# A change to a kernel

A Trainium2 kernel in Tile. Each change is traced through the code before it is run; then its result is given, and at the end why.

## The inputs

From the reference program:

~~~python
D_MODEL = 1024
BATCH = 1
SEQ = 256
DEPTH = 2
HEAD_DIM = 64
GRID_W = 64
Q_BLOCK = 128
EPS = 1e-6
NEG_BIG = -1e30
F_MIN = 1e-6
A_HEADS = 6
A_KV_HEADS = 2
ROPE_THETA = 10000.0
B_HEADS = 4
B_KEY_DIM = 64
B_CHUNK = 64
C_HEADS = 6
C_KV_HEADS = 2
C_BRANCHES = ((128, 1), (512, 4), (2048, 16))
D_FF = 2816
CONV_W = 3
A_W = A_HEADS * HEAD_DIM
B_W = B_HEADS * HEAD_DIM
B_K = B_HEADS * B_KEY_DIM
C_W = C_HEADS * HEAD_DIM
MIX_W = A_W + B_W + C_W
SPLITS = (A_W, A_KV_HEADS * HEAD_DIM, A_KV_HEADS * HEAD_DIM,
          B_K, B_K, B_K, B_W, B_W,
          C_W, C_KV_HEADS * HEAD_DIM, C_KV_HEADS * HEAD_DIM)
IN_W = sum(SPLITS)
CONV_CH = 512
CONV_K = 3
FOX_HEADS = 8
FOX_WIDTH = FOX_HEADS * HEAD_DIM
EVEN_IN = 3 * CONV_CH + 3 * FOX_WIDTH + FOX_HEADS
NSA_GROUPS = 4
NSA_HPG = 4
NSA_HEADS = NSA_GROUPS * NSA_HPG
NSA_WIDTH = NSA_HEADS * HEAD_DIM
NSA_KV = NSA_GROUPS * HEAD_DIM
CMP_LEN = 32
CMP_STRIDE = 16
SLC_LEN = 64
SLC_TOPN = 16
WINDOW = 512
SLC_QCHUNK = 16
def setup_inputs(seed=0):
    out = dict(first_inputs(seed))
    for name, value in second_inputs(seed + 1).items():
        if name != "x":
            out[name + "_2"] = value
    return out
def setup_inputs(seed=0):
    import zlib
    import numpy as np
    out = dict(_drawn_inputs(seed))
    spreads = {}
    factors = {'norm_g': 4.089,
     'a_q_norm': 8.0,
     'a_k_norm': 8.0,
     'b_out_norm': 8.0,
     'c_q_norm': 8.0,
     'c_k_norm': 8.0,
     'conv_b': 5.767,
     'ada_b_2': 5.015,
     'norm_g_2': 2.739,
     'even_q_g_2': 56.248,
     'even_k_g_2': 56.525,
     'odd_b_gate_2': 64.0,
     'odd_q_g_2': 47.817,
     'odd_k_g_2': 43.206,
     'odd_cmp_pos_2': 50.295,
     'rel_table_2': 26.28,
     'even_b_f_2': 30.912,
     'odd_cmp_w1_2': 3.312,
     'odd_cmp_w2_2': 2.738,
     'peer_w_q_2': 3.102,
     'peer_keys_2': 3.149,
     'peer_u_2': 3.807,
     'peer_v_2': 3.122}
    for name, (base, spread) in spreads.items():
        noise = np.random.default_rng([zlib.crc32(name.encode()), seed]).standard_normal(out[name].shape)
        drawn = base * np.exp(spread * noise) if base else spread * noise
        out[name] = jnp.asarray(drawn.astype(out[name].dtype))
    for name, factor in factors.items():
        out[name] = (out[name] * factor).astype(out[name].dtype)
    return out
~~~

## The kernel

This version passes the check below. Parts that the changes do not touch are left out, as marked.

~~~python
from contextlib import ExitStack
import math
import numpy as np
import concourse.bass as bass
import concourse.tile as tile
from concourse import mybir
from concourse.masks import make_identity
F32 = mybir.dt.float32
F32R = mybir.dt.float32r
BF16 = mybir.dt.bfloat16
I32 = mybir.dt.int32
U32 = mybir.dt.uint32
U8 = mybir.dt.uint8
AF = mybir.ActivationFunctionType
OP = mybir.AluOpType
AX = mybir.AxisListType
PSUM = bass.MemoryType.PSUM
S = 256
D = 1024
NCH = 8
EPS = 1e-6
NEG = -1e30
NFF = 22
NE = 128
NH = 112
J_TOP = 72
J_W0 = 38
EARLY = 4
BANKS = [(3, 1), (5, 0)] * 2 + [(3, 1), (5, 0)] * 2
WBUFS = [(5, 4), (8, 6), (5, 4), (8, 6), (5, 4), (4, 3), (5, 4), (4, 3)]
PACE = [1.2, 0.55, 1.2, 0.55, 1.0, 0.0, 0.0, 0.0]
def _blocks(w):
    K, N = w.shape
    return np.ascontiguousarray(
        w.reshape(K // 128, 128, N // 128, 128).transpose(2, 1, 0, 3)
    ).reshape(N // 128, 128, (K // 128) * 128)
def _rows(w, per):
    K, N = w.shape
    return np.ascontiguousarray(
        w.reshape(K // 128 // per, per, 128, N).transpose(0, 2, 1, 3)
    ).reshape(K // 128 // per, 128, per * N)
def _cols(v):
    return v.reshape(-1, 128).T
def _hd(w, o, h):
    return w[:, o + 64 * h : o + 64 * h + 64]
def _dup(g):
    return np.concatenate([g, g])[:, None]
def _pad(v):
    out = np.zeros((128, 1), np.float32)
    out[: v.shape[0], 0] = v
    return out
def _first_w_in(w):
    parts = []
    for h in range(4):
        parts += [_hd(w, 896, h), _hd(w, 1152, h)]
    parts += [w[:, 640:896], w[:, 1664:1920]]
    for c in range(3):
        parts += [_hd(w, 0, c), _hd(w, 0, 3 + c)]
    parts += [w[:, 384:512]]
    for c in range(3):
        parts += [_hd(w, 1920, c), _hd(w, 1920, 3 + c)]
    parts += [w[:, 2304:2432]]
    v = np.concatenate([w[:, 512:640], w[:, 1408:1664], w[:, 2432:2560]], axis=1)
    return _blocks(np.concatenate(parts, axis=1)), _rows(v, 2)
def _first_w_out(w):
# ... lines 66 to 69 left out
    parts.append(w[384:640])
# ... lines 71 to 76 left out
def _even_w_in(w):
    parts = [w[:, 1536:2048], w[:, 2048:2560]]
    for j in range(4):
        for o in (512, 1024, 0):
            parts.append(w[:, o + j * 128 : o + j * 128 + 128])
# ... lines 82 to 87 left out
def _odd_w_in(w):
    parts = [w[:, 1024:1280], w[:, 1280:1536], w[:, 1536:1792], w[:, 2048:2304]]
    for h in _NSA_HEADS:
        parts.append(_hd(w, 0, h))
# ... lines 92 to 99 left out
def _vectors(i):
    cols = []
    at = [0]
    def put(name, a):
        a = np.ascontiguousarray(a, dtype=np.float32)
        assert a.shape[0] == 128
        VEC[name] = (at[0], a.shape[1])
        at[0] += a.shape[1]
        cols.append(a)
# ... lines 109 to 121 left out
    VEC["split"] = (at[0], 0)
    for l in range(2):
# ... lines 124 to 126 left out
        if l == 0:
            VEC["split"] = (VEC["split"][0], at[0])
# ... lines 129 to 140 left out
def _constants():
    c = {}
    sel = np.zeros((128, 12, 32), np.float32)
    for ch in range(12):
        sel[:64, ch, 2 * ch] = 1
        sel[64:, ch, 2 * ch + 1] = 1
    c["c_sel"] = sel.reshape(128, 384)
    c["c_selT"] = np.ascontiguousarray(sel.transpose(2, 1, 0)).reshape(32, 1536)
# ... lines 149 to 172 left out
    for lv in range(7):
        m = 1 << lv
        same = (a[:, None] // (2 * m)) == (a[None, :] // (2 * m))
        masks.append(same & ((a[:, None] // m) != (a[None, :] // m)))
# ... lines 177 to 185 left out
    oh = np.zeros((33, 384), np.float32)
    for k in range(384):
        if dist[k] >= 0:
            oh[bucket[k], k] = 1
        else:
            oh[32, k] = NEG
    c["c_rel"] = oh
# ... lines 193 to 199 left out
def _arrays(i):
# ... lines 201 to 204 left out
    for l in range(2):
        a[f"ada{l}"] = _ada(i["w_ada"][l])
        a[f"win{l}"], a[f"wv{l}"] = _first_w_in(i["w_in"][l])
        a[f"wout{l}"] = _first_w_out(i["w_out"][l])
        a[f"wup{l}"] = _ffn_up(i["w_up"][l])
        a[f"wdn{l}"] = _blocks(i["w_down"][l])
        a[f"ada{2 + l}"] = _ada(i["ada_w_2"][l])
        a[f"pwq{l}"] = _blocks(i["peer_w_q_2"][l])
        keys = i["peer_keys_2"][l]
        kt = np.zeros((128, 256), np.float32)
        kt[:64, :128] = keys[0].T
        kt[64:, 128:] = keys[1].T
        a[f"pk{l}"] = kt
        u = i["peer_u_2"][l].reshape(128, 128, 8, 128)
        a[f"pu{l}"] = np.ascontiguousarray(u.transpose(1, 3, 2, 0)).reshape(128, 128, 1024)
        a[f"pv{l}"] = np.ascontiguousarray(i["peer_v_2"][l].reshape(128, 128, 1024).transpose(1, 0, 2))
    a["ewin"], a["ewv"], a["ewf"] = _even_w_in(i["even_w_in_2"][0])
    a["ewout"] = _blocks(i["even_w_out_2"][0])
    a["owin"], a["owv"], a["owg"] = _odd_w_in(i["odd_w_in_2"][0])
    a["owout"] = _odd_w_out(i["odd_w_out_2"][0])
    w1 = i["odd_cmp_w1_2"][0].reshape(2, 16, 128, 64)
    a["ocw1"] = np.ascontiguousarray(w1.transpose(2, 0, 1, 3)).reshape(128, 2048)
    a["ocw2"] = np.ascontiguousarray(i["odd_cmp_w2_2"][0].transpose(1, 0, 2)).reshape(64, 128)
    a["rel"] = i["rel_table_2"]
    a["vecs"] = _vectors(i)
    a.update(_constants())
    return {k: np.ascontiguousarray(v) for k, v in a.items()}
class Prog:
    def __init__(self, tc, A, out, first=0, last=8):
        self.tc, self.nc, self.A, self.out = tc, tc.nc, A, out
        self.first, self.last = first, last
# ... lines 236 to 241 stand in the diff
        kw = {}
        if space is not None:
            kw["space"] = space
        if side is not None:
            kw["side"] = side
        return self.tc.tile_pool(name=name, bufs=bufs, reuse_waits="tile", **kw)
    def vec(self, name, k=None):
        o, n = VEC[name]
        o -= self.vec0
        return self.vecs[:, o : o + n] if k is None else self.vecs[:, o + k : o + k + 1]
    def background(self):
        self.due += self.pace
# ... lines 254 to 259 stand in the diff
        if (l // 2, self.wn) not in self.csil:
            t = self.csp.tile([128, 1024], F32, name="csil", tag="csil", bufs=1)
            nc.sync.dma_start(t, self.A[f"c{l // 2 + 1}"].to_broadcast([128, 1024]))
            nc.scalar.activation(t, t, AF.Silu)
            self.csil[l // 2, self.wn] = t
        if o == 0:
            self.mods[l] = self.cp.tile([128, 48], F32, name=f"mod{l}")
        raw = self.load(self.A[f"ada{l}"][o], [128, 1024])
        nc.vector.tensor_tensor_reduce(
            out=raw, in0=raw, in1=self.csil[l // 2, self.wn], scale=1.0, scalar=0.0,
            op0=OP.mult, op1=OP.add, accum_out=self.mods[l][:, o : o + 1])
    def need(self, l, k):
        while self.ada and self.ada[0] < (l, 8 * k + 8):
            self.ada_step()
    def split(self, raw, shape, tag="w"):
        nc = self.nc
        hi = self.wp.tile(shape, F32R, name="whi", tag="whi", bufs=self.wbufs[1])
        lo = self.wp.tile(shape, F32R, name="wlo", tag="wlo", bufs=self.wbufs[1])
        nc.scalar.copy(hi, raw)
        nc.vector.tensor_sub(lo, raw, hi)
        return hi, lo
    def weights(self, es, raw, parts):
        self.wn += 1
        self.wbufs = (raw, parts)
        self.wp = self.csp = es.enter_context(self.pool(name=f"wts{self.wn}", bufs=2))
    def load(self, src, shape):
        raw = self.wp.tile(shape, F32, name="raw", tag="raw", bufs=self.wbufs[0])
        self.nc.sync.dma_start(raw, src)
        return raw
    def psum(self, es, mm, att=0):
        self.pn = getattr(self, "pn", 0) + 1
        self.mm = es.enter_context(self.pool(name=f"mm{self.pn}", bufs=mm, space=PSUM))
        if att:
            self.at = es.enter_context(self.pool(name=f"at{self.pn}", bufs=att, space=PSUM))
    def bank(self):
        return self.mm.tile([128, 512], F32, name="mm", tag="mm")
    def bank2(self):
        return self.bank().rearrange("p (a b)->p a b", a=2)
    def behind(self, ins, prev):
        if prev is not None:
            self.tc.add_manual_dep(ins.ins, prev.ins.name,
                                   mybir.DependencyInfo(mybir.DependencyClass.NoSync, mybir.DependencyReason.DATA),
                                   reason="groups of one bank")
    def mm3(self, ps, w, x, start, stop):
        nc = self.nc
        (wh, wl), (xh, xl) = w, x
        a = nc.tensor.matmul(ps, wh, xh, start=start, stop=False)
        nc.tensor.matmul(ps, wh, xl, start=False, stop=False)
        return a, nc.tensor.matmul(ps, wl, xh, start=False, stop=stop)
    def gemm(self, w, blocks, x, consume, kc=8, early=False):
        blocks = list(blocks)
        if early and self.pre is not None:
            n = min(EARLY, len(blocks))
            self.gemm_early(w, blocks[:n], consume)
            blocks = blocks[n:]
        for b in blocks:
            p = self.bank()[:, 0:S]
            self.gemm_block(p, w, b, x, kc)
            consume(b, p)
    def gemm_block(self, p, w, b, x, kc):
        k = 0
        while k < kc:
            kn = min(8, kc - k)
            raw = self.load(w[b][:, k * 128 : (k + kn) * 128].rearrange("p (k n)->p k n", n=128), [128, kn, 128])
            wh, wl = self.split(raw, [128, kn, 128])
            for q in range(kn):
                self.mm3(p, (wh[:, q, :], wl[:, q, :]), (x[0][:, k + q, :], x[1][:, k + q, :]),
                         k + q == 0, k + q == kc - 1)
            k += kn
            self.background()
    def gemm_early(self, w, blocks, consume):
        nc = self.nc
        xa, y = self.pre
        for b in blocks:
            p = self.bank()
            self.gemm_block(p[:, 0 : S + 2], w, b, xa, 8)
            t = self.sq.tile([128, S + 2], F32, name="ev", tag="ev", bufs=2)
            nc.vector.tensor_mul(t[:, 0:S], p[:, 0:S], y)
            nc.scalar.copy(t[:, S : S + 2], p[:, S : S + 2])
            nc.scalar.activation(t[:, 0:S], t[:, 0:S], AF.Identity, bias=t[:, S : S + 1])
            consume(b, t[:, 0:S])
    def gemm_v(self, w, hi, lo, V):
        nc = self.nc
        ps = [self.bank() for _ in range(2)]
        for i in range(4):
            raw = self.load(w[i].rearrange("p (k n)->p k n", n=512), [128, 2, 512])
            wh, wl = self.split(raw, [128, 2, 512])
            for q in range(2):
                k = 2 * i + q
                for tb in range(2):
                    t = slice(tb * 128, tb * 128 + 128)
                    self.mm3r(ps[tb], (hi[:, k, t], lo[:, k, t]), (wh[:, q, :], wl[:, q, :]), k == 0, k == 7)
            self.background()
        for tb in range(2):
            nc.scalar.copy(V[:, tb, :], ps[tb])
    def mm3r(self, ps, w, x, start, stop):
        self.mm3(ps, w, x, start, stop)
    def rsqrt(self, pool, src, P, N, inv_n, tag):
        nc = self.nc
        t = pool.tile([128, 3, N], F32, name=tag, tag=tag)
        v, y, u = (t[:P, k, :] for k in range(3))
        nc.scalar.activation(y, src, AF.Abs_reciprocal_sqrt, bias=self.eps[:P, 0:1], scale=inv_n)
        nc.vector.tensor_scalar(out=v, in0=src, scalar1=inv_n, scalar2=EPS, op0=OP.mult, op1=OP.add)
        nc.vector.scalar_tensor_tensor(out=u, in0=y, scalar=-0.5, in1=y, op0=OP.mult, op1=OP.mult)
        nc.vector.tensor_mul(u, u, v)
        nc.vector.scalar_tensor_tensor(out=y, in0=u, scalar=1.5, in1=y, op0=OP.add, op1=OP.mult)
        return y
    def open_scratch(self):
        self.ns = ExitStack()
        self.nn = getattr(self, "nn", 0) + 1
        self.sq = self.ns.enter_context(self.pool(name=f"np{self.nn}", bufs=1, side="right"))
        self.pairs[1] = tuple(self.sq.tile([128, NCH, S + 2], F32R, name=f"pair1{c}") for c in "hl")
    def close_scratch(self):
        self.ns.close()
    def open_x(self, es, src):
        self.xn = getattr(self, "xn", 0) + 1
        xp = es.enter_context(self.pool(name=f"x{self.xn}", bufs=1, side="right"))
        self.X = xp.tile([128, NCH, S], F32, name="X")
        self.nc.scalar.dma_start(self.X, src.rearrange("p (c t)->p c t", c=NCH))
    def mod_part(self, l, k):
        nc = self.nc
        self.need(l, k)
        t = self.cp.tile([128, 8], F32, name=f"mp{l}{k}")
        nc.vector.tensor_add(t, self.mods[l][:, 8 * k : 8 * k + 8], self.vec(f"ada_b{l}")[:, 8 * k : 8 * k + 8])
        if k in (1, 4):
            nc.vector.scalar_tensor_tensor(out=t, in0=t, scalar=1.0, in1=self.vec(f"ng{l}{k // 4}"),
                                           op0=OP.add, op1=OP.mult)
# ... lines 387 to 390 left out
    def prepare(self, l, which):
# ... lines 392 to 398 left out
        ps = self.ssp.tile([128, 512], F32, name="ss", tag="ss")
        self.ahead = (a, b, ps[:, 0:S], (hi, lo))
    def square(self, c):
        nc = self.nc
        sq = self.sq.tile([128, S], F32, name="sq", tag="sq", bufs=2)
        nc.scalar.activation(sq, self.X[:, c, :], AF.Square)
        nc.tensor.matmul(self.ahead[2], self.ones, sq, start=(c == 0), stop=(c == NCH - 1))
    def norm(self, l, which):
        nc = self.nc
        first = self.ahead is None
        if first:
            a = self.mod_part(l, 1 + 3 * which)
            b = self.mod_part(l, 0 + 3 * which)
            ps = self.ssp.tile([128, 512], F32, name="ss", tag="ss")
# ... lines 413 to 415 left out
        a, b, ss, xa = self.ahead
        self.ahead = None
        y = self.rsqrt(self.sq, ss, 128, S, 1.0 / D, "rs")
        hi, lo = self.h = self.pair(1 - which)
        for c in range(NCH):
            t = self.sq.tile([128, S], F32, name="sq", tag="sq", bufs=2)
# ... lines 422 to 427 left out
    def residual(self, gate, nxt=None):
        nc = self.nc
        if nxt is not None:
            self.prepare(*nxt)
        def consume(b, p):
            x = self.X[:, b, :]
            nc.vector.scalar_tensor_tensor(out=x, in0=p, scalar=gate[:, b : b + 1], in1=x, op0=OP.mult, op1=OP.add)
            if nxt is not None:
# ... lines 436 to 440 left out
        return consume
    def selectors(self, pool, n, nh):
        self.sel = pool.tile([128, n, nh], F32, name="sel")
        self.selT = pool.tile([nh, n, 128], F32, name="selT")
        self.nc.scalar.dma_start(self.sel, self.A["c_sel"].rearrange("p (a b)->p a b", b=32)[:, 0:n, 0:nh])
        self.nc.scalar.dma_start(self.selT, self.A["c_selT"].rearrange("p (a b)->p a b", b=128)[0:nh, 0:n, :])
    def head_ss(self, nh):
        ps = self.ssp.tile([128, 512], F32, name="ss", tag="ss")
        return ps[:nh, 0:S]
    def head_bc(self, rstd, nh, c):
        ps = self.mi.tile([128, 512], F32, name="mi", tag="mi")
        self.nc.tensor.matmul(ps[:, 0:S], self.selT[:nh, c, :], rstd, start=True, stop=True)
        return ps[:, 0:S]
    def probs_T(self, pool, P0, P1, causal):
        nc = self.nc
        pt = self.mi.tile([128, 2, S], F32, name="mi", tag="mi")
        T = pool.tile([128, 2, S], F32, name="PT", tag="PT", bufs=2)
        nc.tensor.transpose(pt[:, 0, 0:128], P0[:, 0:128], self.ident)
        nc.tensor.transpose(pt[:, 0, 128:256], P1[:, 0:128], self.ident)
        if not causal:
            nc.tensor.transpose(pt[:, 1, 0:128], P0[:, 128:256], self.ident)
        nc.tensor.transpose(pt[:, 1, 128:256], P1[:, 128:256], self.ident)
        if causal:
            nc.scalar.copy(T.rearrange("p a b->p (a b)")[:, 0:256], pt.rearrange("p a b->p (a b)")[:, 0:256])
            nc.scalar.copy(T[:, 1, 128:256], pt[:, 1, 128:256])
        else:
            nc.scalar.copy(T, pt)
        return T
    def split_o(self, p, hi, lo, c):
        nc = self.nc
        nc.scalar.copy(hi[:, c, :], p)
        nc.vector.tensor_sub(lo[:, c, :], p, hi[:, c, :])
    def mixers(self, l):
        tc, nc, A = self.tc, self.nc, self.A
        self.norm(l, 0)
# ... lines 476 to 482 stand in the diff
            nc.scalar.dma_start(rope, A["c_rope"].rearrange("p (a b)->p a b", a=2))
            nc.scalar.dma_start(dil, A["c_dil"].rearrange("p (a b)->p a b", a=6))
            levf = wk.tile([128, 8, 128], F32, name="Kt", tag="Kt")
            nc.scalar.dma_start(levf, A["c_lev"].rearrange("p (a b)->p a b", a=8))
            nc.gpsimd.tensor_copy(lev, levf)
            f = big.tile([128, 4, S], F32, name="f")
            q = big.tile([128, 4, S], F32, name="q")
# ... lines 490 to 496 stand in the diff
                if b < 4:
                    nc.scalar.activation(f[:, b, :], p, AF.Sigmoid)
                elif b < 6:
                    for e in range(2):
                        h = 2 * (b - 4) + e
                        src = p[64 * e : 64 * e + 64, :]
                        nc.scalar.copy(q[0:64, h, :], src)
                        nc.vector.tensor_copy(q[64:128, h, :], src)
                elif b < 8:
                    nc.scalar.activation(g[:, b - 6, :], p, AF.Silu)
                else:
                    c = b - 8
                    s = (self.vec(f"aqg{l}") if c < 3 else self.vec(f"akg{l}") if c == 3 else
                         cg if c < 7 else self.vec(f"ckg{l}"))
# ... lines 511 to 538 stand in the diff
                        kT = qg[off : off + 64, q0 + 3, :]
                        sp = self.at.tile([128, 2, S], F32, name="s", tag="s")
                        Pm = wk.tile([128, 2, S], F32, name="P", tag="P")
                        st = wk.tile([128, 8], F32, name="st", tag="st")
                        for qb in range(2):
                            nc.tensor.matmul(sp[:, qb, :], qT[:, qb * 128 : qb * 128 + 128], kT, start=True, stop=True)
                        if mixer == 0:
                            nc.vector.tensor_reduce(out=st[:, 0:2], in_=sp, op=OP.max, axis=AX.X)
                            nc.vector.tensor_scalar(out=st[:, 2:4], in0=st[:, 0:2], scalar1=-0.125, scalar2=None, op0=OP.mult)
                            for qb in range(2):
                                nc.scalar.activation(Pm[:, qb, :], sp[:, qb, :], AF.Exp, bias=st[:, 2 + qb : 3 + qb],
                                                     scale=0.125, accum_out=st[:, 4 + qb : 5 + qb])
                        else:
                            for qb in range(2):
                                nc.vector.tensor_tensor_reduce(
                                    out=Pm[:, qb, :], in0=sp[:, qb, :], in1=dil[:, h, 128 - 128 * qb : 384 - 128 * qb],
                                    scale=1.0, scalar=NEG, op0=OP.add, op1=OP.max, accum_out=st[:, qb : qb + 1])
                            nc.vector.tensor_scalar(out=st[:, 2:4], in0=st[:, 0:2], scalar1=-1.0, scalar2=None, op0=OP.mult)
                            for qb in range(2):
                                nc.scalar.activation(Pm[:, qb, :], Pm[:, qb, :], AF.Exp, bias=st[:, 2 + qb : 3 + qb],
                                                     accum_out=st[:, 4 + qb : 5 + qb])
                        nc.vector.reciprocal(st[:, 6:8], st[:, 4:6])
                        for qb in range(2):
                            nc.vector.tensor_scalar(out=Pm[:, qb, :], in0=Pm[:, qb, :], scalar1=st[:, 6 + qb : 7 + qb],
                                                    scalar2=None, op0=OP.mult)
                        T = self.probs_T(wk, Pm[:, 0, :], Pm[:, 1, :], False)
                        for kb in range(2):
# ... lines 566 to 571 stand in the diff
        nc = self.nc
        lb, oml = self.lower[l]
        if l > 0:
            for h in range(4):
                nc.vector.tensor_scalar(out=f[:, h, :], in0=f[:, h, :], scalar1=oml[:, h : h + 1],
                                        scalar2=lb[:, h : h + 1], op0=OP.mult, op1=OP.add)
        nc.vector.tensor_scalar(out=f, in0=f, scalar1=1e-6, scalar2=None, op0=OP.max)
        lo_, up = slice(0, 64), slice(64, 128)
        pre = big.tile([128, 4, S], F32, name="pre")
        suf = big.tile([128, 4, S], F32, name="suf")
        tots = [big.tile([128, 1024], F32, name="tot0"), big.tile([128, 512], F32, name="tot1")]
        kg = wk.tile([128, 4, S], F32, name="Kt", tag="Kt")
        flat = lambda a: a.rearrange("p h t->p (h t)")
        nc.scalar.activation(tots[0], flat(f), AF.Ln)
        nc.vector.tensor_scalar(out=f, in0=f, scalar1=-1.0, scalar2=1.0, op0=OP.mult, op1=OP.add)
        nc.vector.tensor_scalar(out=kg, in0=f, scalar1=1.2e-38, scalar2=None, op0=OP.max)
        nc.scalar.activation(pre[up], kg[up], AF.Ln)
        nc.scalar.activation(suf[lo_], kg[lo_], AF.Ln)
        nc.scalar.copy(flat(pre)[lo_], tots[0][lo_])
        nc.scalar.copy(flat(suf)[up], tots[0][up])
        at = big.tile([128, 2, 4, S], F32, name="attn")
        nc.gpsimd.memset(at, 0.0)
        Qs = [big.tile([128, 4, S], F32, name=f"Qt{i}") for i in range(2)]
        for t in Qs:
            nc.gpsimd.memset(t, 0.0)
        def score(Kt, Qt, lv):
            for sb in range(2):
                t = slice(sb * 128, sb * 128 + 128)
                ps = self.mi.tile([128, 4, 128], F32, name="mi", tag="mi")
                for h in range(4):
                    nc.tensor.matmul(ps[:, h, :], Kt[:, h, t], Qt[:, h, t], start=True, stop=True)
# ... lines 603 to 608 stand in the diff
            tot = tots[lv % 2][:, 0 : 2 * nb].rearrange("p (b two)->p b two", two=2)
            G = wk.tile([128, nb, m], F32, name="G", tag="G")
            Qt = Qs[lv % 2]
            Kt = wk.tile([128, 4, S], F32, name="Kt", tag="Kt")
            nc.gpsimd.memset(half(Kt, 1)[lo_], 0.0)
            nc.gpsimd.memset(half(Kt, 0)[up], 0.0)
            nc.scalar.activation(G[lo_], half(pre, 1)[lo_], AF.Exp)
            nc.scalar.activation(G[up], half(suf, 0)[up], AF.Exp)
            nc.scalar.activation(half(Kt, 0)[lo_], half(suf, 0)[lo_], AF.Exp)
            nc.scalar.activation(half(Kt, 1)[up], half(pre, 1)[up], AF.Exp)
            nc.vector.tensor_mul(half(Qt, 1)[lo_], half(q, 1)[lo_], G[lo_])
            nc.vector.tensor_mul(half(Qt, 0)[up], half(q, 0)[up], G[up])
            if lv < 7:
                nc.vector.tensor_add(half(pre, 1), half(pre, 1), tot[:, :, 0:1].to_broadcast([128, nb, m]))
                nc.vector.tensor_add(half(suf, 0), half(suf, 0), tot[:, :, 1:2].to_broadcast([128, nb, m]))
                nc.vector.tensor_add(tots[(lv + 1) % 2][:, 0:nb].unsqueeze(2), tot[:, :, 0:1], tot[:, :, 1:2])
                score(Kt, Qt, lv + 1)
            else:
                for sb, r in ((0, lo_), (1, up)):
                    ts = slice(sb * 128, sb * 128 + 128)
                    tt = slice(128 - sb * 128, 256 - sb * 128)
                    ps = self.mi.tile([128, 4, 128], F32, name="mi", tag="mi")
# ... lines 631 to 637 stand in the diff
            for e in range(2):
                h = 2 * c + e
                for sb in range(2):
                    nc.tensor.matmul(o[64 * e : 64 * e + 64, :], V[:, sb, 128 + 64 * h : 192 + 64 * h], at[:, sb, h, :],
# ... lines 642 to 653 stand in the diff
    def ffn(self, l):
        tc, nc, A = self.tc, self.nc, self.A
        self.norm(l, 1)
        with ExitStack() as es:
            big = es.enter_context(self.pool(name=f"ffn{l}", bufs=1))
            wk = es.enter_context(self.pool(name=f"fwk{l}", bufs=2))
            ah = big.tile([128, NFF, S], F32R, name="ah")
            al = big.tile([128, NFF, S], F32R, name="al")
            cw = [self.vec(f"cw{l}{k}") for k in range(3)]
            cb = self.vec(f"cb{l}")
            ys = {}
            def consume(b, p):
                j, e = b // 2, b % 2
                k = j + NFF * e
                y = wk.tile([128, S], F32, name="y", tag=f"y{e}")
                nc.scalar.activation(y, p, AF.Identity, scale=cw[1][:, k : k + 1], bias=cb[:, k : k + 1])
                nc.vector.scalar_tensor_tensor(out=y[:, 1:S], in0=p[:, 0 : S - 1], scalar=cw[0][:, k : k + 1],
                                               in1=y[:, 1:S], op0=OP.mult, op1=OP.add)
                nc.vector.scalar_tensor_tensor(out=y[:, 0 : S - 1], in0=p[:, 1:S], scalar=cw[2][:, k : k + 1],
                                               in1=y[:, 0 : S - 1], op0=OP.mult, op1=OP.add)
                ys[e] = y
                if e == 1:
                    a = ys[0]
                    nc.scalar.activation(a, a, AF.Silu)
                    nc.vector.tensor_mul(y, y, a)
                    nc.scalar.copy(ah[:, j, :], y)
                    nc.vector.tensor_sub(al[:, j, :], y, ah[:, j, :])
            self.gemm(A[f"wup{l}"], range(2 * NFF), self.h, consume, early=True)
            gate = self.mod_part(l, 5)
            self.gemm(A[f"wdn{l}"], range(8), (ah, al), self.residual(gate, (l + 1, 0) if l + 1 < self.last / 2 else None), kc=NFF)
    def even(self):
        tc, nc, A = self.tc, self.nc, self.A
        l = 2
        self.norm(l, 0)
        with ExitStack() as es:
            big = es.enter_context(self.pool(name="ev", bufs=1))
            wk = es.enter_context(self.pool(name="evw", bufs=2))
            self.selectors(big, 12, 24)
# ... lines 692 to 695 left out
            qg = big.tile([128, 8, S], F32, name="qg")
            V = big.tile([128, 2, 512], F32, name="V")
            oh, ol = self.pair(0)
            qs = big.tile([128, 1], F32, name="qs")
            nc.vector.tensor_scalar(out=qs, in0=self.vec("eqg"), scalar1=0.125, scalar2=None, op0=OP.mult)
            ss = self.head_ss(16)
            cu = {}
            def consume(b, p):
                if b < 8:
                    sq = wk.tile([128, S], F32, name="hsq", tag="hsq")
                    nc.scalar.activation(sq, p, AF.Square)
                    nc.scalar.activation(qg[:, b, :], p, AF.Copy, scale=(qs if b < 4 else self.vec("ekg")))
                    nc.tensor.matmul(ss, self.sel[:, b, 0:16], sq, start=(b == 0), stop=(b == 7))
# ... lines 709 to 724 left out
                else:
                    y = cu[1]
                    nc.vector.tensor_mul(y, y, p)
                    nc.scalar.copy(oh[:, j, :], y)
                    nc.vector.tensor_sub(ol[:, j, :], y, oh[:, j, :])
            self.gemm(A["ewin"], range(8), self.h, consume, early=True)
            self.forget_gates(big, L2, R2)
            self.gemm_v(A["ewv"], *self.h, V)
            self.gemm(A["ewin"], range(8, 20), self.h, consume)
            rstd = self.rsqrt(big, ss, 16, S, 1.0 / 64, "rsh")
            for c in range(8):
                bc = self.head_bc(rstd, 16, c)
                nc.vector.tensor_mul(qg[:, c, :], qg[:, c, :], bc)
            for c in range(4):
                o = self.at.tile([128, S], F32, name="o", tag="o")
                for hf in range(2):
                    off = 64 * hf
                    h = 2 * c + hf
                    qT = qg[off : off + 64, c, :]
                    kT = qg[off : off + 64, 4 + c, :]
                    sp = self.at.tile([128, 2, S], F32, name="s", tag="s")
# ... lines 746 to 769 left out
                    nc.tensor.matmul(o[off : off + 64, :], V[:, 0, 64 * h : 64 * h + 64], T[:, 0, :], start=True, stop=False)
                    nc.tensor.matmul(o[off : off + 64, 128:256], V[:, 1, 64 * h : 64 * h + 64], T[:, 1, 128:256],
                                     start=False, stop=True)
                self.split_o(o, oh, ol, 4 + c)
            gate = self.mod_part(l, 2)
            self.gemm(A["ewout"], range(8), (oh, ol), self.residual(gate, (l, 1) if self.last > 5 else None))
    def forget_gates(self, big, L2, R2):
        nc, A = self.nc, self.A
# ... lines 778 to 811 left out
    def odd(self):
        tc, nc, A = self.tc, self.nc, self.A
        l = 3
        self.norm(l, 0)
        with ExitStack() as es:
            big = es.enter_context(self.pool(name="od", bufs=1))
            wk = es.enter_context(self.pool(name="odw", bufs=2))
            self.selectors(big, 12, 24)
# ... lines 820 to 825 left out
            ps = self.mi.tile([128, 512], F32, name="mi", tag="mi")
# ... lines 827 to 830 left out
            with self.pool(name="odfl", bufs=1) as fp:
                flip = fp.tile([128, 128], F32, name="flip")
                nc.scalar.dma_start(flip, A["c_flip"])
                for k in range(8):
# ... lines 835 to 837 left out
                    ps = self.mi.tile([128, 512], F32, name="mi", tag="mi")
# ... lines 839 to 850 left out
            qg = big.tile([128, 8, S], F32, name="qg")
            V = big.tile([128, 2, 512], F32, name="V")
            oh, ol = self.pair(0)
            qs = big.tile([128, 1], F32, name="qs")
            nc.vector.tensor_scalar(out=qs, in0=self.vec("oqg"), scalar1=0.125, scalar2=None, op0=OP.mult)
            ss = self.head_ss(24)
            dst = [(ks, 0, "okg1"), (ks, 1, "okg1"), (kw, 0, "okg2"), (kw, 1, "okg2")]
            def consume(b, p):
# ... lines 859 to 867 left out
                sq = wk.tile([128, S], F32, name="hsq", tag="hsq")
                nc.scalar.activation(sq, p, AF.Square)
# ... lines 870 to 872 left out
                else:
                    nc.scalar.activation(qg[:, n - 4, :], p, AF.Copy, scale=qs)
                nc.tensor.matmul(ss, self.sel[:, n, 0:24], sq, start=(n == 0), stop=(n == 11))
            self.gemm(A["owin"], range(16), self.h, consume, early=True)
# ... lines 877 to 888 left out
            ps = self.mi.tile([128, 512], F32, name="mi", tag="mi")
# ... lines 890 to 893 left out
            self.gemm_v(A["owv"], *self.h, V)
            vcx = big.tile([128, 4, 4, 64], F32, name="vcx")
            nc.gpsimd.memset(vcx, 0.0)
            for kv in range(2):
                ps = self.mi.tile([128, 512], F32, name="mi", tag="mi")
                hp = ps[0:64, 0:60]
                for c in range(16):
                    bl = wk.tile([128, 4, 15], F32, name="bl", tag="bl")
                    src = kk[kv][:, :, bass.DynSlice(2 * c, 15, step=16)]
# ... lines 903 to 908 left out
                if kv == 0:
                    p2 = self.mi.tile([128, 512], F32, name="mi", tag="mi")
# ... lines 911 to 915 left out
                    p3 = self.mi.tile([128, 512], F32, name="mi", tag="mi")
                    nc.tensor.matmul(p3[0:64, 0:64], self.ones[0:64, 0:64], sqp, start=True, stop=True)
                    rc = self.rsqrt(wk, p3[0:64, 0:64], 64, 64, 1.0 / 64, "rsc")
# ... lines 919 to 921 left out
                else:
                    for gi in range(4):
                        p2 = self.mi.tile([128, 512], F32, name="mi", tag="mi")
# ... lines 925 to 927 left out
            rstd = self.rsqrt(big, ss, 24, S, 1.0 / 64, "rsh")
            for n in range(12):
                bc = self.head_bc(rstd, 24, n)
                t = dst[n][0][:, dst[n][1], :] if n < 4 else qg[:, n - 4, :]
                nc.vector.tensor_mul(t, t, bc)
            ncm = (7, 15)
            for c8 in range(8):
                o = self.at.tile([128, S], F32, name="o", tag="o")
                for hf in range(2):
# ... lines 937 to 942 left out
                    qT = qg[r, c8, :]
# ... lines 944 to 948 left out
                    for qb in range(2):
# ... lines 950 to 952 left out
                        sa = self.at.tile([128, 2, S], F32, name="s", tag="s").rearrange("p a b->p (a b)")
                        nc.tensor.matmul(sa[:, 0:n], qT[:, t], ks[r, gc, 0:n], start=True, stop=True)
                        nc.tensor.matmul(sa[:, 256 : 256 + n], qT[:, t], kw[r, gc, 0:n], start=True, stop=True)
                        sc = self.mi.tile([128, 512], F32, name="mi", tag="mi")
                        nc.tensor.matmul(sc[:, 0:16], qT[:, t], kcn[r, gc, :], start=True, stop=True)
                        bias = strip[:, h, S - n :]
                        cb = strip[:, h, bass.DynSlice(159 - 128 * qb, nn, step=16)]
# ... lines 960 to 985 left out
                    pt = self.mi.tile([128, 2, S], F32, name="mi", tag="mi")
# ... lines 987 to 991 left out
                    for i, T in ((0, Ts), (1, Tw)):
                        vo = 256 * i + 64 * gi
                        nc.tensor.matmul(o[r, :], V[:, 0, vo : vo + 64], T[:, 0, :], start=False, stop=False)
                        nc.tensor.matmul(o[r, 128:256], V[:, 1, vo : vo + 64], T[:, 1, 128:256], start=False, stop=(i == 1))
                self.split_o(o, oh, ol, c8)
            gate = self.mod_part(l, 2)
            self.gemm(A["owout"], range(8), (oh, ol), self.residual(gate, (l, 1) if self.last > 7 else None))
    def peer(self, i):
        tc, nc, A = self.tc, self.nc, self.A
        l = 2 + i
        self.norm(l, 1)
        with ExitStack() as es:
            tail = es.enter_context(self.pool(name=f"pt{i}", bufs=1)).tile([128, NE - NH, S], F32, name="tail")
            q = tail[:, 0:8, :]
            def consume(b, p):
                nc.scalar.copy(q[:, b, :], p)
            self.gemm(A[f"pwq{i}"], range(8), self.h, consume, early=True)
# ... lines 1009 to 1013 left out
            wk = es2.enter_context(self.pool(name=f"pw{i}", bufs=1, side="right"))
# ... lines 1015 to 1018 left out
            def pieces(j0, j1):
                out = []
                if j0 < min(j1, NH):
                    out.append((H[:, j0 : min(j1, NH), :], j0, min(j1, NH)))
                if max(j0, NH) < j1:
                    out.append((tail[:, max(j0, NH) - NH : j1 - NH, :], max(j0, NH), j1))
# ... lines 1025 to 1030 left out
            def scatter(t0, n):
                ps = self.mi.tile([128, 4, 128], F32, name="mi", tag="mi")
# ... lines 1033 to 1049 left out
            for j in range(NE):
# ... lines 1051 to 1060 left out
                while tasks and spent < n_top * (j + 1) / J_TOP:
                    cost, task = tasks.pop(0)
# ... lines 1063 to 1072 left out
                while T < min(ready, S * (j - J_W0) / (NE - 2.0 - J_W0)):
                    scatter(T, j + 1 if j % 2 == 1 else j)
                    T += 4
            while T < S:
# ... lines 1077 to 1079 left out
            with ExitStack() as es3:
# ... lines 1081 to 1083 left out
                self.pace = 0.5
                acc = [self.bank2() for _ in range(4)]
                for j in range(NE):
# ... lines 1087 to 1099 left out
                    self.background()
                gate = self.mod_part(l, 5)
                self.sq = wk
# ... lines 1103 to 1105 left out
    def topk_tasks(self, i, big, wk, q, keys, ijg):
# ... lines 1107 to 1116 left out
        def heads(tb, h):
            def f():
                ps = self.mi.tile([128, 512], F32, name="mi", tag="mi")
# ... lines 1120 to 1155 left out
        def finish(tb):
# ... lines 1157 to 1162 left out
            ps = self.mi.tile([128, 512], F32, name="mi", tag="mi")
# ... lines 1164 to 1169 left out
        for tb in range(2):
            out += [(4.2, heads(tb, h)) for h in range(8)]
            out.append((1.0, lambda tb=tb: index(tb)))
            out += [(2.0, lambda p=p, hh=hh: lookup(p, hh)) for p in range(2) for hh in range(4)]
            out.append((0.8, lambda tb=tb: finish(tb)))
# ... lines 1175 to 1196 left out
    def build(self):
        tc, nc, A = self.tc, self.nc, self.A
        with ExitStack() as es:
            self.cp = es.enter_context(self.pool(name="const", bufs=1))
            self.mi = es.enter_context(self.pool(name="mi", bufs=2, space=PSUM))
            self.ssp = es.enter_context(self.pool(name="ss", bufs=1, space=PSUM))
# ... lines 1203 to 1225 left out
            for st in range(self.first, self.last):
                if vs is None or st == 4:
                    if vs is not None:
# ... lines 1229 to 1237 left out
                with ExitStack() as ws:
                    self.weights(ws, *WBUFS[st])
                    self.psum(ws, *BANKS[st])
                    self.pace = PACE[st]
# ... lines 1242 to 1254 left out
    A = {}
# ... lines 1256 to 1258 left out
        A[name] = nc.dram_tensor(n, a.shape, mybir.dt.from_np(a.dtype), kind="ExternalInput").ap()
# ... lines 1260 to 1266 left out
~~~

## The check

Each version is built for the chip and then run in the instruction-level simulator with its race detector on. The run must end, and the outputs must be finite and agree with the reference within bounds. A version can fail by a data race, a semaphore race, a deadlock, NaN or inf, wrong values, a read of memory that it has not written, or a refusal by the build. The simulator fills memory that was never written with NaN and refuses most reads of bytes that still belong to an earlier tile. Tile gives a tile its slot at its first write; tiles of one tag take their slots in the order in which the code first writes them, while other ready work may be reordered; a deadlock over slots is found when the kernel is built.

## Change 1, to the kernel above

~~~diff
--- before.py
+++ after.py
@@ -236,6 +236,7 @@
         self.wn = 0
         self.ada = []
         self.due, self.pace = 0.0, 0.0
+        self.side, self.turn, self.spin = [], 0.0, 0.0
         self.pre = None
         self.ahead = None
     def pool(self, name, bufs, space=None, side=None):
@@ -254,6 +255,25 @@
         while self.due >= 1.0 and self.ada:
             self.due -= 1.0
             self.ada_step()
+        self.turn += self.spin
+        while self.turn >= 1.0 and self.side:
+            self.turn -= 1.0
+            self.step()
+    def beside(self, gens, spin):
+        self.side += gens
+        self.turn, self.spin = 0.0, spin
+    def step(self):
+        g = self.side[0]
+        try:
+            next(g)
+        except StopIteration:
+            self.side.pop(0)
+    def drain(self):
+        while self.side:
+            n = len(self.side)
+            self.step()
+            if len(self.side) == n:
+                self.side.append(self.side.pop(0))
     def ada_step(self):
         nc = self.nc
         l, o = self.ada.pop(0)
@@ -476,7 +496,7 @@
         with ExitStack() as es:
             big = es.enter_context(self.pool(name=f"mix{l}", bufs=1))
             wk = es.enter_context(self.pool(name=f"mwk{l}", bufs=2))
-            self.selectors(big, 8, 16)
+            self.selectors(big, 4, 8)
             rope = big.tile([128, 2, S], F32, name="rope")
             dil = big.tile([128, 6, 384], F32, name="dil")
             lev = big.tile([128, 8, 128], U8, name="lev")
@@ -490,7 +510,7 @@
             g = big.tile([128, 2, S], F32, name="g")
             qg = big.tile([128, 8, S], F32, name="qg")
             V = big.tile([128, 2, 512], F32, name="V")
-            ss = self.head_ss(16)
+            ss = {}
             cg = big.tile([128, 1], F32, name="cg")
             nc.vector.tensor_scalar(out=cg, in0=self.vec(f"cqg{l}"), scalar1=0.125, scalar2=None, op0=OP.mult)
             def consume(b, p):
@@ -511,28 +531,31 @@
                     sq = wk.tile([128, S], F32, name="hsq", tag="hsq")
                     nc.scalar.activation(sq, p, AF.Square)
                     nc.scalar.activation(qg[:, c, :], p, AF.Copy, scale=s)
-                    nc.tensor.matmul(ss, self.sel[:, c, 0:16], sq, start=(c == 0), stop=(c == 7))
-            self.gemm(A[f"win{l}"], range(16), self.h, consume, early=True)
-            self.gemm_v(A[f"wv{l}"], *self.h, V)
+                    if c % 4 == 0:
+                        ss[c // 4] = self.head_ss(8)
+                    nc.tensor.matmul(ss[c // 4], self.sel[:, c % 4, :], sq, start=(c % 4 == 0), stop=(c % 4 == 3))
             oh, ol = self.pair(0)
-            rstd = self.rsqrt(wk, ss, 16, S, 1.0 / 64, "Kt")
-            swap = list(range(16, 32)) + list(range(16))
-            for c in range(8):
-                bc = self.head_bc(rstd, 16, c)
-                if c < 4:
-                    sh = wk.tile([128, S], F32, name="rsh", tag="rsh")
-                    nc.vector.stream_shuffle(sh, qg[:, c, :], swap)
-                    nc.gpsimd.tensor_mul(sh, sh, rope[:, 1, :])
-                    nc.vector.tensor_mul(qg[:, c, :], qg[:, c, :], rope[:, 0, :])
-                    nc.vector.tensor_add(qg[:, c, :], qg[:, c, :], sh)
-                nc.vector.tensor_mul(qg[:, c, :], qg[:, c, :], bc)
-            self.hgrn(l, big, wk, f, q, g, V, lev, oh, ol)
-            for mixer in range(2):
+            def attend(mixer):
                 q0 = 4 * mixer
                 vo = 384 * mixer
+                rstd = self.rsqrt(wk, ss[mixer], 8, S, 1.0 / 64, "Kt")
+                swap = list(range(16, 32)) + list(range(16))
+                for n in (3, 0, 1, 2):
+                    c = q0 + n
+                    bc = self.head_bc(rstd, 8, n)
+                    if mixer == 0:
+                        sh = wk.tile([128, S], F32, name="rsh", tag="rsh")
+                        nc.vector.stream_shuffle(sh, qg[:, c, :], swap)
+                        nc.gpsimd.tensor_mul(sh, sh, rope[:, 1, :])
+                        nc.vector.tensor_mul(qg[:, c, :], qg[:, c, :], rope[:, 0, :])
+                        nc.vector.tensor_add(qg[:, c, :], qg[:, c, :], sh)
+                    nc.vector.tensor_mul(qg[:, c, :], qg[:, c, :], bc)
+                    if n == 0:
+                        yield
                 for c in range(3):
                     o = self.at.tile([128, S], F32, name="o", tag="o")
                     for hf in range(2):
+                        yield
                         off = 64 * hf
                         h = 3 * hf + c
                         qT = qg[off : off + 64, q0 + c, :]
@@ -566,6 +589,15 @@
                             nc.tensor.matmul(o[off : off + 64, :], V[:, kb, vo + off : vo + off + 64], T[:, kb, :],
                                              start=(kb == 0), stop=(kb == 1))
                     self.split_o(o, oh, ol, 3 * mixer + c)
+            w = A[f"win{l}"]
+            self.gemm(w, range(8, 12), self.h, consume, early=True)
+            self.gemm_v(A[f"wv{l}"], *self.h, V)
+            self.beside([attend(0)], 0.8)
+            self.gemm(w, range(0, 8), self.h, consume)
+            self.beside([self.hgrn(l, big, wk, f, q, g, V, lev, oh, ol)], 1.0)
+            self.gemm(w, range(12, 16), self.h, consume)
+            self.beside([attend(1)], 0.0)
+            self.drain()
             gate = self.mod_part(l, 2)
             self.gemm(A[f"wout{l}"], range(8), (oh, ol), self.residual(gate, (l, 1) if self.last > 2 * l + 1 else None))
     def hgrn(self, l, big, wk, f, q, g, V, lev, oh, ol):
@@ -603,6 +635,7 @@
                 nc.vector.copy_predicated(at[:, sb, :, t], lev[:, lv : lv + 1, :].to_broadcast([128, 4, 128]), ps)
         score(f, q, 0)
         for lv in range(8):
+            yield
             m = 1 << lv
             nb = 1024 // (2 * m)
             half = lambda a, e: flat(a).rearrange("p (b two m)->p b two m", two=2, m=m)[:, :, e, :]
@@ -631,7 +664,8 @@
                     for h in range(4):
                         nc.tensor.matmul(ps[:, h, :], Kt[r, h, ts], Qt[r, h, tt], start=True, stop=True)
                     nc.scalar.copy(at[:, sb, :, tt], ps)
-        ss = self.head_ss(4)
+        yield
+        ss = self.head_ss(8)
         oc = wk.tile([128, 2, S], F32, name="oc", tag="oc", bufs=1)
         for c in range(2):
             o = self.at.tile([128, S], F32, name="o", tag="o")
@@ -642,12 +676,12 @@
                                      start=(sb == 0), stop=(sb == 1))
             sq = wk.tile([128, S], F32, name="hsq", tag="hsq")
             nc.scalar.activation(sq, o, AF.Square)
-            nc.tensor.matmul(ss, self.sel[:, c, 0:4], sq, start=(c == 0), stop=(c == 1))
+            nc.tensor.matmul(ss, self.sel[:, c, :], sq, start=(c == 0), stop=(c == 1))
             nc.vector.scalar_tensor_tensor(out=oc[:, c, :], in0=o, scalar=self.vec(f"bog{l}"), in1=g[:, c, :],
                                            op0=OP.mult, op1=OP.mult)
-        rstd = self.rsqrt(wk, ss, 4, S, 1.0 / 64, "Kt")
+        rstd = self.rsqrt(wk, ss, 8, S, 1.0 / 64, "Kt")
         for c in range(2):
-            bc = self.head_bc(rstd, 4, c)
+            bc = self.head_bc(rstd, 8, c)
             nc.vector.tensor_mul(oc[:, c, :], oc[:, c, :], bc)
             nc.scalar.copy(oh[:, 6 + c, :], oc[:, c, :])
             nc.vector.tensor_sub(ol[:, 6 + c, :], oc[:, c, :], oh[:, 6 + c, :])
~~~

### Trace

**Step 1. Hunks in order.**
- `__init__`: adds `side`, `turn`, `spin`.
- `background`/`beside`/`step`/`drain`: advance generators between gemm blocks; `drain` is round-robin.
- `selectors(big, 4, 8)`: `sel` [128,4,8], `selT` [8,4,128].
- `ss = {}`: one `ss`-tag PSUM tile per mixer, from `ssp` (bufs=1).
- `consume`: `head_ss(8)` at c%4==0; the norm and rope code moves into the generator `attend`, touching tags `Kt`, `rsh`, `mi`, `o`, `s`, `P`, `st`, `PT`.
- New order: blocks 8–11, `gemm_v`, blocks 0–7 beside `attend(0)`, blocks 12–15 beside `hgrn`, `attend(1)`, `drain`.
- `hgrn`: a yield per level and one before `ss`; widths 4 become 8.

**Step 2. Do the selectors still fit?** `_constants` sets `sel[:64,ch,2*ch]` and `sel[64:,ch,2*ch+1]`. For ch 0..3 these are columns 0..7, so `sel[:, c % 4, :]` fills rows 0..7 and `selT[:8, n, :]` reads rows 2n and 2n+1. In `hgrn`, c is 0 or 1; rows 4..7 are written as 0 by the `start=True` matmul, which gives 1/sqrt(EPS)=1000, finite, times selector zeros. Values are unchanged.

**Step 3. The trace order by hand.** With kc=8, each block calls `background()` once, inside `gemm_block`, before its `consume`. `attend` has 1+6 yields, so 8 `next` calls. A1 is `rsqrt` plus n=3,0. A2 is n=1,2, the `o` tile call, then a yield. A3..A8 are the heads (c,hf) = (0,0),(0,1),(1,0),(1,1),(2,0),(2,1), with `split_o` at the end of A4, A6 and A8.

Blocks 0–7, spin 0.8: `turn` runs 0.8, 1.6, 1.4, 1.2, 1.0, 0.8, 1.6, 1.4 before subtraction. The fifth value is a float sum: 1.6−1=0.6000000000000001, then 1.4000000000000001, 1.2000000000000002, and 1.0000000000000002 or nearby. Either way the total is 6.4, so six steps, A1..A6.

Blocks 12–15, spin 1.0, `side=[attend(0), hgrn]`: block 12 runs A7, block 13 runs A8 and pops the generator, block 14 runs H1 (preamble, `score(f, q, 0)`), block 15 runs H2 (lv 0).

`drain`, `side=[hgrn, attend(1)]`: H3 (lv1), B1, H4 (lv2), B2, H5 (lv3), B3, H6 (lv4), B4, H7 (lv5), B5, H8 (lv6), B6, H9 (lv7), B7, H10 (tail, popped), B8.

**Step 4. Is any input traced after its reader?** `attend(0)` needs `ss[0]`, `qg[:,0:4]` (blocks 8–11) and `V`; all are traced before `beside`. `hgrn` needs `f`, `q`, `g` (blocks 0–7), finished before H1. B1 needs `ss[1]` and `qg[:,4:8]`, completed by `consume(15)` before `drain`. Order (3,0,1,2) normalises k and all three q chunks by A2/B2, ahead of the first head. Where `self.pre` is set, `early=True` still covers four blocks (8–11) through `gemm_early`, which passes `b` to the same `consume`. Every producer precedes its reader.

**Step 5. Tag `ss`, one slot.** The norm's `ss` is last read by `rsqrt` in `norm`. `ss[0]` is first written in `consume(8)`, last read in A1. `ss[1]` is first written in `consume(12)`, last read in B1. The `hgrn` tile is first written in H10, after B1, and `prepare` takes the next after `drain`. Lifetimes are disjoint in trace order, so the single bank suffices. Each group opens with `start=True` and is alone in its bank.

**Step 6. Tag `Kt`, two slots.** First writes: `levf` (released after the gpsimd copy), A1's `rsqrt` tile (read to A2), `kg` (H1), lv0 `Kt` (H2), lv1 `Kt` (H3), B1's `rsqrt` tile (read to B2), lv2 `Kt` (H4), and so on. In H4 the B1 tile is live and lv1's `Kt` was last read in H3's `score`, so the second slot is free. B2 then finishes `rstd`. Never more than two are live. The `rsqrt` tile is [128,3,256] fp32, 3 KiB, under the 4 KiB of `Kt`.

**Step 7. Tag `o`.** `BANKS` gives (3,1) for stages 0 and 2, and `self.psum(ws, *BANKS[st])` opens `at` with bufs=1. The bank count agrees: mm 3 + `s` 1 + `o` 1 + `mi` 2 + `ss` 1 = 8. The dispatch of stages is left out; (5,0) opens no `at` pool, so `mixers` needs the (3,1) entries. Tag `o` has one slot.

Can two `o` tiles be live at once? Up to B6 no: `split_o` for c=1 ends B6, which then calls `tile()` for c=2's `o` (call it o2) and yields. H9 touches no `o`. B7 runs (c=2, hf=0):
`nc.tensor.matmul(o[off : off + 64, :], V[...], T[:, kb, :], start=(kb == 0), ...)` with off=0. This is o2's first write, so o2 takes the slot. Its release depends on all accessors: the hf=1 matmuls and `split_o`, both in B8.

H10 is traced between them: `o = self.at.tile([128, S], F32, name="o", tag="o")`, written by the `V`×`at` matmuls for c=0, then again for c=1. These first writes follow o2's, so they must wait for o2's release, which needs B8 although B8 is traced later.

**Step 8. Can the scheduler run B8 ahead of H10's blocked part?** Ready work may be reordered, but first writes within a tag keep code order. B8 first-writes these tags:
- `s`, `P`, `st`, `PT`: H10 has none of them, so they are free to move.
- `mi`: `probs_T` does `pt = self.mi.tile([128, 2, S], F32, name="mi", tag="mi")`, first written by the transposes.

H10 also first-writes `mi`: `bc = self.head_bc(rstd, 8, c)` allocates `mi` twice, traced before B8's `pt`. So `pt` cannot be first written before those two matmuls. They read `rstd`, from `rsqrt(wk, ss, 8, ...)`; `ss` accumulates `sq`, and `sq` is `activation(sq, o, AF.Square)` of `hgrn`'s `o`.

The chain closes on itself: `hgrn`'s `o` waits for o2's release; that waits for B8's matmuls into `o[64:128]`, which read `T`; `T` is copied from `pt`; `pt` follows `head_bc`'s `mi` tiles; those need `rstd`, `ss`, `sq` and `hgrn`'s `o`. The two `mi` slots do not help, since the block is the write order. The drain counts do not depend on the rounding in step 3: `attend(0)` ends at block 13 with six earlier steps. The cycle is already present in layer 0.

**Step 9. Remaining places.** `oh, ol = self.pair(0)` is now written from A4 onwards while gemms still read `self.h`; `norm(l, 0)` sets `self.h = self.pair(1 - which)`, pair 1, a different pair. `self.pre` is consumed by blocks 8–11, before A4, and the body of `pair` is left out. `split_o` chunks 0–5 and `hgrn` chunks 6–7 are disjoint. `gemm_v` holds two of three `mm` banks. `sel` and `selT` shrink and no tile is added, so no space sum is needed. `o` stays open across yields with interleaved `s` and `mi` matmuls, which sit in other banks and leave its written-bits alone.

**Step 10. Weighing.** Values, producers, `ss` and `Kt` close. The one fault is the slot cycle on the single-slot tag `o`, locked by the first-write order of `mi`. It holds on every schedule and is met when the kernel is built, before any simulation. The forecast is a deadlock over slots found by the build.

Verdict before the run: it deadlocks (chance of passing: 6 in 100).

### Result

The version deadlocked.

~~~text
DeadlockException: Deadlock detected!
Tile mm_1683 (needed by I-1690, InstMatmult from kernel.py::326) is waiting for a slot of tag 'mm' (without tag= or offset=, a tile's tag is its name) of pool 'mm1' (bufs=3); all of that tag's slots are held by mm_1560, mm_1603, mm_1643.
Tile whi_1726 (needed by I-1728, InstTensorCopy from kernel.py::298) is waiting for a slot of tag 'whi' (without tag= or offset=, a tile's tag is its name) of pool 'wts1' (bufs=4); all of that tag's slots are held by whi_1563, whi_1606, whi_1646, whi_1686.
Tile o_1489 (needed by I-1490, InstMatmult from kernel.py::675) is waiting for a slot of tag 'o' (without tag= or offset=, a tile's tag is its name) of pool 'at1' (bufs=1); all of that tag's slots are held by o_1442.
If the tiles on a line above must be live at the same time, raise bufs= for their tag or give some of them another tag.
  line 1296, in kernel: with tile.TileContext(nc) as tc:
~~~

## Trying a fix

Steps 7 and 8 found it: `o_1489` is the tail's `o` of `hgrn`, `o_1442` is `attend(1)`'s last chunk, pool `at1`, bufs=1. The `mm_1683` and `whi_1726` lines are output-gemm tiles stalled behind it. The tail needs a slot that no open chunk holds; `mi` supplies one.

~~~diff
--- before.py
+++ after.py
@@ -669,5 +669,5 @@
         oc = wk.tile([128, 2, S], F32, name="oc", tag="oc", bufs=1)
         for c in range(2):
-            o = self.at.tile([128, S], F32, name="o", tag="o")
+            o = self.mi.tile([128, S], F32, name="mi", tag="mi")
             for e in range(2):
                 h = 2 * c + e
~~~

No `mi` tile lives across a `yield`, so the tail's two outputs, then both `head_bc` tiles, find the two slots free in written order and never wait for B8. The last `attend(1)` chunk keeps `o` alone. No PSUM bank is added: [128, S] fp32 is 1 KiB, inside the existing `mi` slot. The accumulation groups are unchanged. The risk left is a second fault in code left out or in values, which the build deadlock hid; it looks small. Chance of passing: 90 in 100.

The patched version passed the check.

The run confirms that moving the tail's `o` to `mi` is enough: this single line was tested alone, though not run on a chip. It cures the fault and keeps the whole interleaving. The tail no longer uses tag `o`, which it shared with `attend`; its two outputs now share the two `mi` slots with `head_bc` and `probs_T`. Queueing `attend(1)` ahead of `hgrn`, so that B8 is traced before H10, is another place to mend; it was not run. That the `mm` and `whi` lines belong to the output gemm is likely, not shown by the run.

## Why change 1 failed

The deciding rule is stated with the check: a tile takes its slot at its first write, and tiles of one tag are first written in code order. When a tile is held across a `yield` and the other generator needs its slot, that request waits for the holder's remaining work. The wait never ends if that work depends in turn on the waiting tile, as it does here through the first-write order of `mi`.

Before the change `hgrn` ran whole before the mixer loop, and each chunk of that loop reached `split_o` before the next `o` was written, so one slot was enough.

On a chip. The build stops while the instructions are being ordered, so no program exists and nothing reaches a chip.

The trace in hindsight. Steps 7 and 8 decided it, on the order from step 3, and all three hold.

Step 7 had to assume the stage dispatch, which stands in left-out lines; the message settles the buffer counts of the pools `mm1` and `at1`, and their names fit layer 0. Step 8's `mi` link comes from the write-order rule and is not named in the message. Step 9 rested on the left-out bodies of `pair` and the setting of `self.pre`; the patched version keeps that generator order, as well as the `ss` and `Kt` use of steps 5 and 6, and passes the check.

To carry over. When generators are interleaved, write out the order of their steps and, for each tile held across a `yield`, count the other generator's tiles of that tag traced in the gap against bufs. If they and the held tile together exceed it, check whether the holder's remaining work depends on the blocked tile, for example through data or because it first-writes another tag behind tiles that depend on the blocked one.
